# A change to a kernel

A Trainium2 kernel in Tile for eight cores. Each change is traced through the code before it is run; then its result is given, and at the end why.

## The inputs

From the reference program:

~~~python
D_MODEL = 1024
BATCH = 1
SEQ = 512
DEPTH = 1
CONV_WIDTH = 1024
CONV_K = 3
MLSTM_HEADS = 8
MLSTM_DQK = 128
MLSTM_DV = 128
MLSTM_CHUNK = 64
MLSTM_QK_W = MLSTM_HEADS * MLSTM_DQK
MLSTM_V_W = MLSTM_HEADS * MLSTM_DV
RMS_EPS = 1e-6
N_BRANCHES = 2
N_EXPERTS = 64
N_GROUPS = 8
TOPK_GROUPS = 4
GROUP_SCORE_TOPK = 2
TOP_K = 8
D_EXPERT = 256
D_SHARED = 256
ROUTED_SCALE = 2.5
PLE_DIM = 256
ALPHA = (2 * DEPTH) ** 0.25
BETA = (8 * DEPTH) ** -0.25
LN_EPS = 1e-5
IN_WIDTH = 3 * CONV_WIDTH + 2 * MLSTM_QK_W + 2 * MLSTM_V_W + 2 * MLSTM_HEADS + N_BRANCHES * D_MODEL
kernel_name = 'hybrid_conv_mlstm_moe_deepnorm'
_drawn_inputs = setup_float32
def setup_float32(seed: int = 0) -> dict:
    key = jax.random.key(0)
    ks = jax.random.split(key, 32)
    def nrm(k, shape, scale):
        return jax.random.normal(k, shape, jnp.float32) * scale
    H = MLSTM_HEADS
    return {
        'x': nrm(ks[0], (BATCH, SEQ, D_MODEL), 1.0),
        'p': nrm(ks[1], (DEPTH, BATCH, SEQ, PLE_DIM), 1.0),
        'w_in': nrm(ks[2], (DEPTH, D_MODEL, IN_WIDTH), D_MODEL ** -0.5),
        'conv_w': nrm(ks[3], (DEPTH, CONV_K, CONV_WIDTH), CONV_K ** -0.5),
        'b_igate': nrm(ks[4], (DEPTH, H), 0.1),
        'b_fgate': jnp.linspace(3.0, 6.0, H, dtype=jnp.float32)[None, :] + nrm(ks[5], (DEPTH, H), 0.1),
        'mlstm_norm_g': 1.0 + nrm(ks[6], (DEPTH, MLSTM_V_W), 0.02),
        'w_branch_a': nrm(ks[7], (DEPTH, CONV_WIDTH, D_MODEL), BETA * CONV_WIDTH ** -0.5),
        'w_branch_b': nrm(ks[8], (DEPTH, MLSTM_V_W, D_MODEL), BETA * MLSTM_V_W ** -0.5),
        'w_out': nrm(ks[9], (DEPTH, D_MODEL, D_MODEL), BETA * D_MODEL ** -0.5),
        'ln1_g': 1.0 + nrm(ks[10], (DEPTH, D_MODEL), 0.02),
        'ln1_b': nrm(ks[11], (DEPTH, D_MODEL), 0.02),
        'w_router': nrm(ks[12], (DEPTH, D_MODEL, N_EXPERTS), D_MODEL ** -0.5),
        'router_bias': nrm(ks[13], (DEPTH, N_EXPERTS), 0.01),
        'w_exp_gate': nrm(ks[14], (DEPTH, N_EXPERTS, D_MODEL, D_EXPERT), D_MODEL ** -0.5),
        'w_exp_up': nrm(ks[15], (DEPTH, N_EXPERTS, D_MODEL, D_EXPERT), D_MODEL ** -0.5),
        'w_exp_down': nrm(ks[16], (DEPTH, N_EXPERTS, D_EXPERT, D_MODEL), BETA * D_EXPERT ** -0.5),
        'w_sh_gate': nrm(ks[17], (DEPTH, D_MODEL, D_SHARED), D_MODEL ** -0.5),
        'w_sh_up': nrm(ks[18], (DEPTH, D_MODEL, D_SHARED), D_MODEL ** -0.5),
        'w_sh_down': nrm(ks[19], (DEPTH, D_SHARED, D_MODEL), BETA * D_SHARED ** -0.5),
        'w_ple_gate': nrm(ks[20], (DEPTH, D_MODEL, D_MODEL), D_MODEL ** -0.5),
        'w_ple_proj': nrm(ks[21], (DEPTH, PLE_DIM, D_MODEL), BETA * PLE_DIM ** -0.5),
        'ln2_g': 1.0 + nrm(ks[22], (DEPTH, D_MODEL), 0.02),
        'ln2_b': nrm(ks[23], (DEPTH, D_MODEL), 0.02),
    }
def setup_float32(seed=0):
    import zlib
    import numpy as np
    out = dict(_drawn_inputs(seed))
    spreads = {}
    factors = {'b_igate': 64.0, 'mlstm_norm_g': 4.488, 'ln2_g': 7.997, 'ln2_b': 8.225}
    for name, (base, spread) in spreads.items():
        noise = np.random.default_rng([zlib.crc32(name.encode()), seed]).standard_normal(out[name].shape)
        drawn = base * np.exp(spread * noise) if base else spread * noise
        out[name] = __import__('jax').numpy.asarray(drawn.astype(out[name].dtype))
    for name, factor in factors.items():
        out[name] = (out[name] * factor).astype(out[name].dtype)
    return out
def setup_inputs():
    return {k: jnp.asarray(v).astype(jnp.bfloat16) for k, v in setup_float32(0).items()}
~~~

## The kernel

This version passes the check below. Parts that the changes do not touch are left out, as marked.

~~~python
from concourse import mybir
import concourse.bass as bass
from concourse.libnrt import CoreAddress, get_dma_mask_from_physical, logical_to_physical_core_id
ACT = mybir.ActivationFunctionType
ALU = mybir.AluOpType
BF = mybir.dt.bfloat16
F32 = mybir.dt.float32
ALPHA = 2.0 ** 0.25
N_CORES = 8
CAP = 32
LIMIT = CAP
WINDOW = 4000
WOUT_TOP, BEFORE_MX, BEFORE_X1, AFTER_X1 = 6, 2, 7, 2
def input_shard_spec():
    sh = ("core_a", "core_b", "hbm")
    return {
        "conv_w": (None, None, sh),
        "b_igate": (None, sh),
        "b_fgate": (None, sh),
        "mlstm_norm_g": (None, sh),
        "w_branch_a": (None, None, sh),
        "w_branch_b": (None, None, sh),
        "w_exp_gate": (None, sh, None, None),
        "w_exp_up": (None, sh, None, None),
        "w_exp_down": (None, sh, None, None),
        "w_sh_gate": (None, None, sh),
        "w_sh_up": (None, None, sh),
        "w_sh_down": (None, sh, None),
        "w_ple_gate": (None, None, sh),
        "w_ple_proj": (None, None, sh),
    }
def kernel(tc, ins, outs):
    nc = tc.nc
    out = outs[0]
    G = [list(range(N_CORES))]
    pid = nc.sync.partition_id()
    vpid = nc.vector.partition_id()
    def sync_dep(later, earlier, why):
        tc.add_manual_dep(
            later.ins,
            earlier.ins.name,
            mybir.DependencyInfo(mybir.DependencyClass.Sync, mybir.DependencyReason.DATA),
            reason=why,
        )
    with tc.sbuf_pool(name="sb", bufs=1) as sb, tc.psum_pool(name="ps", bufs=8) as psp, tc.manual_schedule():
        def ps(shape, dt=F32, name="ps"):
            return psp.tile(shape, dt, name=name, tag="ps")
        pools = {"cur": sb}
        def P(shape, dt, name, tag=None):
            return sb.tile(shape, dt, name=name, tag=tag or name)
        mixctx = tc.sbuf_pool(name="mix", bufs=1)
        pools["cur"] = mixctx.__enter__()
        def T(shape, dt, name, tag=None, bufs=None):
            kw = {"bufs": bufs} if bufs else {}
            return pools["cur"].tile(shape, dt, name=name, tag=tag or name, **kw)
# ... lines 56 to 63 left out
        col = {CI: 0, CO: 1024, CV: 2048, Q: 3072, K: 4096, V: 5120, O: 6144, M0: 7184, M1: 8208}
        def load_win(b):
            nc.sync.dma_start(
                out=wvg[:, :, 0:128] if b == V else win[:, b],
                in_=ins["w_in"][0, :, bass.ds(pid * 128 + col[b], 128)].rearrange("(k p) c -> p k c", p=128),
            )
# ... lines 70 to 90 left out
        lnp = {}
        def load_ln(nm):
            lnp[nm] = P([128, 512], BF, nm)
            for f in range(2):
                load(lnp[nm][64 * f:64 * f + 64, :], ins[nm][0, 512 * f:512 * f + 512].partition_broadcast(64))
        chain = []
        behind, pending = [], []
        window = [WINDOW]
        def load(out, in_, ns=120):
            d = nc.sync.dma_start(out=out, in_=in_)
            if pending:
                sync_dep(d, pending.pop(), "leave the queue to the exchange")
            total = ns
            for before, ns_before in reversed(chain):
                if total + ns_before > window[0]:
                    sync_dep(d, before, "keep few loads in flight")
                    break
                total += ns_before
            chain.append((d, ns))
        psb = T([128, 4, 256], BF, "psb")
        load(psb[:], ins["p"][0, 0].rearrange("(p t) c -> p t c", t=4), 760)
        wpp = P([128, 2, 128], BF, "wpp")
        load(wpp[:], ins["w_ple_proj"][0].rearrange("(k p) c -> p k c", p=128))
        load_ln("ln1_g")
        load_ln("ln1_b")
        wrb = P([128, 8, 64], BF, "wrb")
        load(wrb[:].rearrange("p (f c) e -> p f c e", f=2), ins["w_router"][0].rearrange("(f p c) e -> p f c e", f=2, c=4), 370)
        rbb = P([64, 64], BF, "rbb")
        load(rbb[:], ins["router_bias"][0].partition_broadcast(64))
        xres = P([128, 512], BF, "xres")
        for f in range(2):
            load(xres[64 * f:64 * f + 64, :], x[0, bass.ds(pid * 64, 64), 512 * f:512 * f + 512])
        wout = P([128, 8, 1024], BF, "wout", tag="big16")
        def load_wout(qs):
            for q in qs:
                load(wout[:, q], ins["w_out"][0, 128 * q:128 * q + 128], 790)
        load_wout(range(WOUT_TOP))
        wpg = P([128, 8, 128], BF, "wpg")
        wsgu = P([128, 2, 8, 32], BF, "wsgu")
        wg = P([128, 8, 8, 256], BF, "wg")
        wu = P([128, 8, 8, 256], BF, "wu")
        wd = P([128, 8, 2, 1024], BF, "wd")
        wsd = P([128, 1024], BF, "wsd")
        todo = []
        for e in range(8):
            for dst, src in ((wg, "w_exp_gate"), (wu, "w_exp_up"), (wd, "w_exp_down")):
                for h in range(2):
                    if dst is wd:
                        todo.append((wd[:, e, h], ins[src][0, e, 128 * h:128 * h + 128]))
                    else:
                        todo.append((dst[:, e, 4 * h:4 * h + 4], ins[src][0, e].rearrange("(p k) c -> p k c", k=8)[:, 4 * h:4 * h + 4]))
        def load_experts(n):
            for _ in range(min(n, len(todo))):
                d, src = todo.pop(0)
                load(d, src, 790)
        marks = P([1, 8], F32, "marks")
        def mark():
            behind.append(nc.gpsimd.memset(marks[:, len(behind) % 8:len(behind) % 8 + 1], 0.0))
            pending.append(behind[-1])
        ident = P([128, 128], BF, "ident")
        identf = P([128, 128], F32, "identf")
        alphaI = P([128, 2, 128], BF, "alphaI")
        trii = P([128, 128], F32, "trii")
        tris = P([128, 128], BF, "tris")
        onesf = P([128, 128], F32, "onesf")
        pair = P([128, 128], F32, "pair")
        iota = P([128, CAP], F32, "iota")
        iota8 = P([1, 8], F32, "iota8")
        nc.gpsimd.iota(iota8[:], pattern=[[1, 8]], base=0, channel_multiplier=0, allow_small_or_imprecise_dtypes=True)
        half_m = P([128, 1], F32, "half_m")
        warm_in = P([128, 512], BF, "warm_in")
# ... lines 162 to 167 left out
        nc.vector.memset(warm_in[:], 0.0)
        nc.gpsimd.memset(half_m[:], -0.5)
        nc.gpsimd.memset(onesf[:], 1.0)
        nc.scalar.preload_act_table_set("natural_log_exp_and_others")
# ... lines 172 to 181 left out
        nc.vector.scalar_tensor_tensor(out=alphaI[:, 1, :], in0=identf[:], scalar=ALPHA, in1=alphaI[:, 0, :], op0=ALU.mult, op1=ALU.subtract)
        def warm(n, cols=512):
            p = ps([128, 512], name="warm")
            for _ in range(n):
                nc.tensor.matmul(out=p[:, 0:cols], lhsT=ident[:], rhs=warm_in[:, 0:cols], start=True, stop=True)
        warm(5)
        def bcast(dst, src, stream=0, **kw):
            with tc.collective(replica_groups=G, shared_outs=[dst], sems=1, stream=stream) as cc:
                inc = cc.remote_dma_broadcast_einops(dst, src, remote_sem=cc.sems[0], **kw)
                cc.wait_inc(cc.sems[0], inc, acquire=[dst])
# ... lines 192 to 231 left out
        po = ps([128, 4, 128])
        def zo(i):
            for k in range(8):
                nc.tensor.matmul(out=po[:, i, :], lhsT=xT[:, k, 128 * i:128 * i + 128], rhs=win[:, O, k, :], start=(k == 0), stop=(k == 7))
# ... lines 236 to 252 left out
        nc.scalar.copy(ogt[:], po[:])
        def zT(b):
            p = ps([128, 512])
            for k in range(8):
                nc.tensor.matmul(out=p[:], lhsT=win[:, b, k, :], rhs=xT[:, k, :], start=(k == 0), stop=(k == 7))
            return p
# ... lines 259 to 262 left out
        D = []
        for i in range(4):
            Di = T([128, 512 - 128 * i], BF, f"D{i}")
            nc.scalar.activation(Di[:], pM[:, 128 * i:512], ACT.Exp, scale=-1.0, bias=av[:, i:i + 1])
            nc.gpsimd.affine_select(out=Di[:, 0:128], in_=Di[:, 0:128], pattern=[[1, 128]], compare_op=ALU.is_ge, fill=0.0, base=0, channel_multiplier=-1)
            D.append(Di)
        cwf = T([128, 3], F32, "cwf")
        nc.gpsimd.tensor_copy(cwf[:], cw[:])
        nc.vector.tensor_tensor(out=u[:, 2:514], in0=zT(CV)[:], in1=cit[:], op=ALU.mult)
        cvt = T([128, 512], F32, "cvt")
        nc.vector.tensor_scalar(out=cvt[:], in0=u[:, 0:512], scalar1=cwf[:, 0:1], scalar2=None, op0=ALU.mult)
        nc.vector.scalar_tensor_tensor(out=cvt[:], in0=u[:, 1:513], scalar=cwf[:, 1:2], in1=cvt[:], op0=ALU.mult, op1=ALU.add)
        nc.vector.scalar_tensor_tensor(out=cvt[:], in0=u[:, 2:514], scalar=cwf[:, 2:3], in1=cvt[:], op0=ALU.mult, op1=ALU.add)
        kT = T([128, 512], BF, "kT")
        nc.vector.tensor_copy(kT[:], zT(K)[:])
        qT = T([128, 512], BF, "qT")
        nc.scalar.mul(qT[:], zT(Q)[:], 128.0 ** -0.5)
        nc.scalar.activation(ogt[:], ogt[:], ACT.Tanh, scale=0.5)
        rbf = P([64, 64], F32, "rbf")
        nc.gpsimd.tensor_copy(rbf[:], rbb[:])
        ng2 = T([128, 128], F32, "ng2")
        nc.gpsimd.tensor_scalar(out=ng2[:], in0=ngb[:], scalar1=0.5, scalar2=None, op0=ALU.mult)
        pco = ps([128, 512])
        def part(p, b, ks):
            for k in ks:
                nc.tensor.matmul(out=p[:], lhsT=win[:, b, k, :], rhs=xT[:, k, :], start=(k == 0), stop=(k == 7))
        part(pco, CO, range(0, 4))
        W = []
        for i in range(4):
# ... lines 292 to 294 left out
            nc.vector.tensor_tensor(out=Wi[:], in0=pS[:], in1=D[i][:], op=ALU.mult)
            W.append(Wi)
        pMt = ps([128, 4])
        for i in range(4):
            nc.tensor.matmul(out=pMt[:, i:i + 1], lhsT=Mr[:, 128 * i:128 * i + 128], rhs=onesf[0:1, 0:1], start=True, stop=True)
        enm = T([128, 4], F32, "enm")
        nc.vector.tensor_tensor(out=enm[:], in0=pMt[:], in1=Fc[:], op=ALU.add)
        nc.scalar.activation(enm[:], enm[:], ACT.Exp, scale=-1.0)
        part(pco, CO, range(4, 8))
        nc.gpsimd.tensor_scalar(out=ogt[:], in0=ogt[:], scalar1=1.0, scalar2=None, op0=ALU.add)
        nc.gpsimd.tensor_tensor(out=ogt[:], in0=ogt[:], in1=ng2[:].unsqueeze(1).to_broadcast([128, 4, 128]), op=ALU.mult)
        pnd = [ps([128, 2, 129]), ps([128, 2, 129])]
        for j in range(4):
            for i in range(j + 1):
                nc.tensor.matmul(out=pnd[j // 2][:, j % 2, :], lhsT=W[i][:, 128 * (j - i):128 * (j - i) + 128], rhs=va[:, i, :], start=(i == 0), stop=(i == j))
        yaT = T([128, 512], BF, "yaT")
        nc.vector.tensor_tensor(out=yaT[:], in0=pco[:], in1=cvt[:], op=ALU.mult)
        ybT = T([128, 512], BF, "ybT", tag="cit")
        gt0 = T([128, 512], BF, "gt0")
        gt1 = T([128, 512], BF, "gt1")
        inc = ccb.remote_dma_broadcast_einops(yaA[:], yaT[:], remote_sem=ccb.sems[0], repeat="R (p k) f -> S (R p) k f", sizes={"k": 8})
        ccb.wait_inc(ccb.sems[0], inc, acquire=[yaA[:]])
        mark()
        load_wout(range(WOUT_TOP, WOUT_TOP + 1))
        pm1 = ps([128, 512])
        part(pm1, M1, range(8))
        ssq = T([128, 4], F32, "ssq")
        junk = T([128, 128], F32, "junk")
        den = T([128, 4], F32, "den")
        t2 = T([128, 4], F32, "t2")
        for h in range(2):
            nc.scalar.activation(den[:, 2 * h:2 * h + 2], pnd[h][:, :, 128], ACT.Abs)
        for j in range(4):
            nc.scalar.activation(junk[:], pnd[j // 2][:, j % 2, 0:128], ACT.Square, scale=128.0 ** -0.5, accum_out=ssq[:, j:j + 1])
        nc.vector.tensor_tensor(out=den[:], in0=den[:], in1=enm[:], op=ALU.max)
        nc.vector.scalar_tensor_tensor(out=t2[:], in0=den[:], scalar=1e-6, in1=den[:], op0=ALU.mult, op1=ALU.mult)
        nc.vector.tensor_tensor(out=t2[:], in0=t2[:], in1=ssq[:], op=ALU.add)
        sc = T([128, 4], F32, "sc")
        nc.gpsimd.tensor_tensor(out=sc[:], in0=t2[:], in1=half_m[:].to_broadcast([128, 4]), op=ALU.pow)
        nc.scalar.activation(gt1[:], pm1[:], ACT.Tanh, scale=0.5)
        pm0 = ps([128, 512])
# ... lines 336 to 350 left out
        inc = ccb.remote_dma_broadcast_einops(ybA, ybT[:], remote_sem=ccb.sems[1], repeat="R (p k) f -> S (R p) k f", sizes={"k": 8})
        ccb.wait_inc(ccb.sems[1], inc, acquire=[ybA])
        cxb.__exit__(None, None, None)
        mxA = T([128, 8, 64], BF, "mxA")
        x1A = P([128, 8, 1024], BF, "x1big", tag="big16b")[:, 0:4, :]
        gA = P([128, 4, 8], BF, "gA")
        cx = tc.collective(replica_groups=G, shared_outs=[mxA[:], x1A, gA[:]], sems=3, stream=1)
        cc = cx.__enter__()
        mark()
        load_wout(range(WOUT_TOP + 1, 8))
        load(wpg[:], ins["w_ple_gate"][0].rearrange("(p k) c -> p k c", k=8), 760)
        load(wsgu[:, 0], ins["w_sh_gate"][0].rearrange("(p k) c -> p k c", k=8), 180)
        load(wsgu[:, 1], ins["w_sh_up"][0].rearrange("(p k) c -> p k c", k=8), 180)
        load_experts(BEFORE_MX)
        for g in (gt0, gt1):
            nc.gpsimd.tensor_scalar(out=g[:], in0=g[:], scalar1=0.5, scalar2=0.5, op0=ALU.mult, op1=ALU.add)
        mxa = T([128, 512], F32, "mxa", tag="f0")
        nc.vector.tensor_tensor(out=mxa[:], in0=gt0[:], in1=pA[:], op=ALU.mult)
        pgb = ps([128, 2, 4, 128], BF)
        for n, nm in enumerate(("ln1_g", "ln1_b")):
            for c in range(4):
                nc.tensor.transpose(out=pgb[:, n, c, :], in_=lnp[nm][:].rearrange("q (p c) -> q c p", c=4)[:, c, :], identity=ident[:])
        gbT = T([128, 2, 4, 2, 64], BF, "gbT", tag="gbT")
        nc.scalar.copy(gbT[:].rearrange("p n c f q -> p (n c f q)"), pgb[:].rearrange("p n c q -> p (n c q)"))
        wrg = P([128, 8, 64], F32, "wrg")
        for f in range(2):
            nc.vector.tensor_tensor(
                out=wrg[:, 4 * f:4 * f + 4, :], in0=wrb[:, 4 * f:4 * f + 4, :],
                in1=gbT[:, 0, :, f, :], op=ALU.mult)
        ph = [ps([128, 256]), ps([128, 256])]
        for h in range(2):
            for f in range(2):
                for n in range(2):
                    nc.tensor.matmul(out=ph[h][64 * f:64 * f + 64, :], lhsT=alphaI[:, n, 64 * f:64 * f + 64], rhs=xres[:, 256 * h:256 * h + 256], start=(n == 0), stop=False)
        mxb = T([128, 512], F32, "mxb", tag="f1")
        mx = T([128, 512], BF, "mx", tag="kT")
        pB = [ps([128, 256]), ps([128, 256])]
        for h in range(2):
            for k in range(8):
                nc.tensor.matmul(out=pB[h][:], lhsT=wb[:, k, :], rhs=ybA[:, k, 256 * h:256 * h + 256], start=(k == 0), stop=(k == 7))
        for h in range(2):
            hs = slice(256 * h, 256 * h + 256)
            nc.vector.tensor_tensor(out=mxb[:, hs], in0=gt1[:, hs], in1=pB[h][:], op=ALU.mult)
            nc.vector.tensor_tensor(out=mx[:, hs], in0=mxa[:, hs], in1=mxb[:, hs], op=ALU.add)
        inc = cc.remote_dma_broadcast_einops(mxA[:], mx[:], remote_sem=cc.sems[0], rearrange="R q (S a) -> S q R a")
        cc.wait_inc(cc.sems[0], inc, acquire=[mxA[:]])
        mark()
        load_experts(BEFORE_X1)
        pT = T([128, 2, 4, 128], BF, "pT")
        ppt = ps([128, 2, 4, 128], BF)
        for kk in range(2):
            for t in range(4):
                nc.tensor.transpose(out=ppt[:, kk, t, :], in_=psb[:, t, 128 * kk:128 * kk + 128], identity=ident[:])
        nc.scalar.copy(pT[:], ppt[:])
        psum_gb = ps([64, 2, 64])
        for n in range(2):
            for f in range(2):
                for c in range(4):
                    nc.tensor.matmul(out=psum_gb[:, n, :], lhsT=gbT[:, n, c, f, :], rhs=wrb[:, 4 * f + c, :], start=(f == 0 and c == 0), stop=(f == 1 and c == 3))
        gbw = P([64, 2, 64], F32, "gbw")
        nc.vector.tensor_scalar(out=gbw[:, 0, :], in0=psum_gb[:, 0, :], scalar1=-1.0, scalar2=None, op0=ALU.mult)
        nc.vector.tensor_copy(gbw[:, 1, :], psum_gb[:, 1, :])
        ppj = ps([128, 4, 128])
        for t in range(4):
            for kk in range(2):
                nc.tensor.matmul(out=ppj[:, t, :], lhsT=pT[:, kk, t, :], rhs=wpp[:, kk, :], start=(kk == 0), stop=(kk == 1))
        ppr = P([128, 4, 128], F32, "ppr")
        nc.scalar.mul(ppr[:], ppj[:], 0.5)
        for h in range(2):
            for k in range(8):
                for f in range(2):
                    lo = 512 * f + 256 * h
                    nc.tensor.matmul(out=ph[h][64 * f:64 * f + 64, :], lhsT=mxA[:, k, :], rhs=wout[:, k, lo:lo + 256], start=False, stop=(k == 7))
        mixctx.__exit__(None, None, None)
        moectx = tc.sbuf_pool(name="moe", bufs=1, reuse_waits="tile")
        pools["cur"] = moectx.__enter__()
        def norm_stats(pin, tagp):
            pmm = ps([128, 2], name="pmm")
            nc.tensor.matmul(out=pmm[:], lhsT=onesf[0:1, :], rhs=eps[:], start=True, stop=False)
            st = T([128, len(pin), 6], F32, tagp + "st")
            for n in range(len(pin)):
                nc.vector.bn_stats(out=st[:, n, :], in_=pin[n])
            mv = T([128, 2], F32, tagp + "mv")
            nc.vector.bn_aggr(out=mv[:], in_=st[:])
            nc.vector.scalar_tensor_tensor(out=mv[:, 1:2], in0=mv[:, 0:1], scalar=mv[:, 0:1], in1=mv[:, 1:2], op0=ALU.mult, op1=ALU.add)
            nc.tensor.matmul(out=pmm[:], lhsT=pair[:], rhs=mv[:], start=False, stop=True)
            mm = T([128, 2], F32, tagp + "mm")
            nc.vector.tensor_copy(mm[:], pmm[:])
            va_ = T([128, 1], F32, tagp + "va")
            nc.vector.scalar_tensor_tensor(out=va_[:], in0=mm[:, 0:1], scalar=mm[:, 0:1], in1=mm[:, 1:2], op0=ALU.mult, op1=ALU.subtract, reverse1=True)
            rs = T([128, 1], F32, tagp + "rs")
            nc.gpsimd.tensor_tensor(out=rs[:], in0=va_[:], in1=half_m[:], op=ALU.pow)
            return mm, rs
        def norm_half(h, c, out, pin, pieces, mm, rs, g, b):
            for n, (c0, w) in enumerate(pieces):
                if c0 // 256 == h:
                    hs = slice(c0, c0 + w)
                    nc.vector.scalar_tensor_tensor(out=c[:, hs], in0=pin[n], scalar=mm[:, 0:1], in1=g[:, hs], op0=ALU.subtract, op1=ALU.mult)
            hs = slice(256 * h, 256 * h + 256)
            nc.vector.scalar_tensor_tensor(out=out[:, hs], in0=c[:, hs], scalar=rs[:], in1=b[:, hs], op0=ALU.mult, op1=ALU.add)
        r1 = T([128, 512], F32, "r1")
        pxt = ps([128, 4, 128])
        xrT = T([128, 4, 128], F32, "xrT")
        pin1 = [ph[0][:], ph[1][:]]
        mm1, rs1 = norm_stats(pin1, "n1")
        for h in range(2):
            nc.scalar.copy(r1[:, 256 * h:256 * h + 256], ph[h][:])
        for c in range(4):
            nc.tensor.transpose(out=pxt[:, c, :], in_=r1[:].rearrange("q (p c) -> q c p", c=4)[:, c, :], identity=identf[:])
        nc.scalar.copy(xrT[:], pxt[:])
        warm(3)
        plg = ps([64, 64])
        for c in range(4):
            for f in range(2):
                nc.tensor.matmul(out=plg[:], lhsT=xrT[:, c, 64 * f:64 * f + 64], rhs=wrg[:, 4 * f + c, :], start=(c == 0 and f == 0), stop=(c == 3 and f == 1))
        c1 = T([128, 512], F32, "n1c")
        x1 = T([128, 512], F32, "x1")
        x1b = T([128, 512], BF, "x1b")
        inc = 0
        for h in range(2):
            hs = slice(256 * h, 256 * h + 256)
            norm_half(h, c1, x1b, pin1, ((0, 256), (256, 256)), mm1, rs1, lnp["ln1_g"], lnp["ln1_b"])
            for f in range(2):
                lo = 512 * f + 256 * h
                inc += cc.remote_dma_broadcast_einops(
                    x1A[:, :, lo:lo + 256], x1b[64 * f:64 * f + 64, hs], remote_sem=cc.sems[1],
                    repeat="R (p t) f -> S (R p) t f", sizes={"t": 4})
        cc.wait_inc(cc.sems[1], inc, acquire=[x1A])
        mark()
        load_experts(AFTER_X1)
        lg = T([64, 64], F32, "lg")
        nc.vector.scalar_tensor_tensor(out=lg[:], in0=gbw[:, 0, :], scalar=mm1[0:64, 0:1], in1=plg[:], op0=ALU.mult, op1=ALU.add)
        nc.vector.scalar_tensor_tensor(out=lg[:], in0=lg[:], scalar=rs1[0:64, :], in1=gbw[:, 1, :], op0=ALU.mult, op1=ALU.add)
        sco = T([64, 64], F32, "sco")
        nc.scalar.activation(sco[:], lg[:], ACT.Tanh, scale=0.5)
        nc.vector.tensor_scalar(out=sco[:], in0=sco[:], scalar1=0.5, scalar2=0.5, op0=ALU.mult, op1=ALU.add)
        sel = T([64, 64], F32, "sel")
        nc.vector.tensor_tensor(out=sel[:], in0=sco[:], in1=rbf[:], op=ALU.add)
        srt = T([64, 8, 8], F32, "srt")
        for g in range(8):
            nc.vector.max(out=srt[:, g, :], in_=sel[:, 8 * g:8 * g + 8])
        gsc = T([64, 8], F32, "gsc")
        nc.vector.tensor_tensor(out=gsc[:], in0=srt[:, :, 0], in1=srt[:, :, 1], op=ALU.add)
        gso = T([64, 8], F32, "gso")
        nc.vector.max(out=gso[:], in_=gsc[:])
        gpen = T([64, 8], F32, "gpen")
        nc.vector.tensor_scalar(out=gpen[:], in0=gsc[:], scalar1=gso[:, 3:4], scalar2=-1.0e30, op0=ALU.is_lt, op1=ALU.mult)
        selm = T([64, 8, 8], F32, "selm")
        nc.vector.tensor_tensor(out=selm[:], in0=sel[:].rearrange("p (g e) -> p g e", g=8), in1=gpen[:].unsqueeze(2).to_broadcast([64, 8, 8]), op=ALU.add)
        top = T([64, 8], F32, "top")
        nc.vector.max(out=top[:], in_=selm[:].rearrange("p g e -> p (g e)"))
        wsel = T([64, 64], F32, "wsel")
        nc.vector.scalar_tensor_tensor(out=wsel[:], in0=selm[:].rearrange("p g e -> p (g e)"), scalar=top[:, 7:8], in1=sco[:], op0=ALU.is_ge, op1=ALU.mult)
        wsum = T([64, 1], F32, "wsum")
        nc.vector.reduce_sum(out=wsum[:], in_=wsel[:], axis=mybir.AxisListType.X)
        wrec = T([64, 1], F32, "wrec")
        nc.vector.reciprocal(wrec[:], wsum[:])
        gat = T([64, 64], BF, "gat")
        nc.vector.tensor_scalar(out=gat[:], in0=wsel[:], scalar1=wrec[:], scalar2=2.5, op0=ALU.mult, op1=ALU.mult)
        inc = cc.remote_dma_broadcast_einops(gA[:], gat[:], remote_sem=cc.sems[2], rearrange="R (p t) (S e) -> S (R p) t e", sizes={"t": 4})
        cc.wait_inc(cc.sems[2], inc, acquire=[gA[:]])
        mark()
        load_experts(6)
        for t in range(4):
            load(wsd[32 * t:32 * t + 32, :], ins["w_sh_down"][0])
        load_ln("ln2_g")
        load_ln("ln2_b")
        load_experts(48)
        cx.__exit__(None, None, None)
        warm(9)
        x1T = T([128, 8, 4, 128], BF, "x1T", tag="c8")
        for t in range(4):
            pt = ps([128, 8, 128], BF)
            for k in range(8):
                nc.tensor.transpose(out=pt[:, k, :], in_=x1A[:, t, :].rearrange("p (d k) -> p k d", k=8)[:, k, :], identity=ident[:])
            nc.vector.tensor_copy(x1T[:, 0:5, t, :], pt[:, 0:5])
            nc.scalar.copy(x1T[:, 5:8, t, :], pt[:, 5:8])
        ppg = ps([128, 4, 128])
        def ple_gate(ts):
            for t in ts:
                for k in range(8):
                    nc.tensor.matmul(out=ppg[:, t, :], lhsT=x1T[:, k, t, :], rhs=wpg[:, k, :], start=(k == 0), stop=(k == 7))
        ple_gate((0,))
        msk = T([128, 4, 8], BF, "msk")
        nc.vector.tensor_scalar(out=msk[:], in0=gA[:], scalar1=0.0, scalar2=None, op0=ALU.is_gt)
        ppos = ps([128, 64])
        nc.tensor.matmul(out=ppos[:, 0:32], lhsT=tris[:], rhs=msk[:].rearrange("p t e -> p (t e)"), start=True, stop=True)
        nc.tensor.matmul(out=ppos[0:1, 32:64], lhsT=ones_b[:], rhs=msk[:].rearrange("p t e -> p (t e)"), start=True, stop=True)
        ple_gate((1, 2))
        GT = T([128, 9, 128], BF, "GT")
        pos = T([128, 32], F32, "pos")
        nc.vector.scalar_tensor_tensor(out=pos[:], in0=ppos[:, 0:32], scalar=1.0, in1=msk[:].rearrange("p t e -> p (t e)"), op0=ALU.add, op1=ALU.mult)
        count = T([1, 32], F32, "count")
        nc.scalar.copy(count[:], ppos[0:1, 32:64])
        S = T([128, 32, CAP], BF, "S")
        SW = T([128, 32, CAP], BF, "SW")
        for t in range(4):
            sl = slice(8 * t, 8 * t + 8)
            nc.vector.tensor_tensor(
                out=S[:, sl, :], in0=iota[:].unsqueeze(1).to_broadcast([128, 8, CAP]),
                in1=pos[:, sl].unsqueeze(2).to_broadcast([128, 8, CAP]), op=ALU.is_equal)
            nc.gpsimd.tensor_tensor(
                out=SW[:, sl, :], in0=S[:, sl, :],
                in1=gA[:, t, :].unsqueeze(2).to_broadcast([128, 8, CAP]), op=ALU.mult)
        xe = P([128, 8, 4, 256], BF, "xe", tag="big16")
        n_ev = 0
        for tp in range(2):
            for k in range(8):
                pg = ps([128, 2, 256])
                for tt in range(2):
                    t = 2 * tp + tt
                    nc.tensor.matmul(out=pg[:, tt, :], lhsT=x1A[:, t, :].rearrange("p (d k) -> p k d", k=8)[:, k, :], rhs=S[:, 8 * t:8 * t + 8, :].rearrange("p e c -> p (e c)"), start=True, stop=True)
                eng = nc.vector.tensor_copy if n_ev % 2 == 1 and n_ev != 15 else nc.scalar.copy
                n_ev += 1
                eng(xe[:, k, 2 * tp:2 * tp + 2, :], pg[:])
        ple_gate((3,))
        plt = T([128, 4, 128], F32, "plt")
        nc.scalar.activation(plt[:], ppg[:], ACT.Tanh, scale=0.5)
        psh = ps([128, 2, 128])
        for gu in range(2):
            for k in range(8):
                for t in range(4):
                    nc.tensor.matmul(out=psh[32 * t:32 * t + 32, gu, :], lhsT=wsgu[:, gu, k, :], rhs=x1T[:, k, t, :], start=(k == 0), stop=(k == 7))
        shs = T([128, 128], F32, "shs")
        nc.scalar.activation(shs[:], psh[:, 0, :], ACT.Silu)
        nc.vector.tensor_tensor(out=GT[:, 8, :], in0=shs[:], in1=psh[:, 1, :], op=ALU.mult)
        nc.vector.scalar_tensor_tensor(out=x1[:], in0=c1[:], scalar=rs1[:], in1=lnp["ln1_b"][:], op0=ALU.mult, op1=ALU.add)
        ple = T([128, 4, 128], BF, "ple")
        nc.vector.scalar_tensor_tensor(out=ple[:], in0=plt[:], scalar=1.0, in1=ppr[:], op0=ALU.add, op1=ALU.mult)
        pleA = T([64, 8, 128], BF, "pleA")
        bcast(pleA[:], ple[:], rearrange="R (S p) t c -> S (p t) R c", sizes={"t": 4})
        oe = P([128, 8, 1024], BF, "oe", tag="big16b")
        r2 = T([128, 512], F32, "r2")
        def gate_up(e):
            pgu = ps([128, 2, 2, 4, CAP])
            for gu, w in ((0, wg), (1, wu)):
                for f in range(2):
                    for k in range(8):
                        nc.tensor.matmul(out=pgu[:, gu, f], lhsT=w[:, e, k, 128 * f:128 * f + 128], rhs=xe[:, k, :, CAP * e:CAP * e + CAP], start=(k == 0), stop=(k == 7))
            sg = T([128, 2, 128], BF, "sg", bufs=2)
            nc.scalar.activation(sg[:], pgu[:, 0].rearrange("p f t c -> p f (t c)"), ACT.Silu)
            hT = T([128, 2, 128], BF, "hT", bufs=2)
            nc.vector.tensor_tensor(out=hT[:], in0=sg[:], in1=pgu[:, 1].rearrange("p f t c -> p f (t c)"), op=ALU.mult)
            return hT
        def down(e, hT):
            for hf in range(2):
                pd = ps([128, 512])
                for f in range(2):
                    nc.tensor.matmul(out=pd[:], lhsT=hT[:, f, :], rhs=wd[:, e, f, 512 * hf:512 * hf + 512], start=(f == 0), stop=(f == 1))
                eng = nc.vector.tensor_copy if hf == 0 else nc.scalar.copy
                eng(oe[:, e, 512 * hf:512 * hf + 512], pd[:])
        def crowded():
            yy = P([128, 4, 1024], F32, "yy", tag="big16")
            gres = T([128, 4, 8], F32, "gres")
# ... lines 605 to 609 left out
            with tc.If(n_over > 0):
# ... lines 611 to 626 left out
                with tc.For_i(0, n_over) as i:
                    e = nc.values_load(which[:, bass.ds(i, 1)], min_val=0, max_val=7)
                    for f in range(2):
                        pgx, pux = banks[2 * f:2 * f + 2]
                        for w, pp in ((wg, pgx), (wu, pux)):
                            for k in range(8):
                                nc.tensor.matmul(out=pp[:], lhsT=w[:, bass.ds(e, 1), k, 128 * f:128 * f + 128].squeeze(1), rhs=x1T[:, k].rearrange("p t c -> p (t c)"), start=(k == 0), stop=(k == 7))
                        nc.scalar.activation(sgx[:], pgx[:], ACT.Silu)
                        nc.vector.tensor_tensor(out=hx[:, :, f].rearrange("p j (t c) -> p t j c", t=4), in0=sgx[:].rearrange("p (t j c) -> p t j c", t=4, j=4), in1=pux[:].rearrange("p (t j c) -> p t j c", t=4, j=4), op=ALU.mult)
                    for j in range(4):
                        for hf in range(2):
                            pd = banks[(2 * j + hf) % 4]
                            for f in range(2):
                                nc.tensor.matmul(out=pd[:], lhsT=hx[:, j, f], rhs=wd[:, bass.ds(e, 1), f, 512 * hf:512 * hf + 512].squeeze(1), start=(f == 0), stop=(f == 1))
                            ys = yy[:, j, 512 * hf:512 * hf + 512]
                            nc.vector.scalar_tensor_tensor(out=ys, in0=pd[:], scalar=g2[:, j, bass.ds(e, 1)], in1=ys, op0=ALU.mult, op1=ALU.add)
                nc.vector.tensor_copy(oe[:, 0:4, :], yy[:])
                nc.vector.memset(GT[:, 0:4, :], 0.0)
                for t in range(4):
                    ts = slice(32 * t, 32 * t + 32)
                    for j in range(4):
                        nc.vector.tensor_copy(GT[ts, j, 32 * j:32 * j + 32], ident[ts, ts])
        prev = gate_up(0)
        for e in range(1, 8):
            cur = gate_up(e)
            if e == 7:
                crowded()
            down(e - 1, prev)
            prev = cur
            if e == 1:
                pGT = ps([128, 8, 128], BF)
                for ee in range(8):
# ... lines 659 to 661 left out
            if e == 2:
                ppl = ps([128, 512])
                for f in range(2):
                    nc.tensor.matmul(out=ppl[64 * f:64 * f + 64, :], lhsT=ident[0:64, 0:64], rhs=pleA[:, 4 * f:4 * f + 4, :].rearrange("p r c -> p (r c)"), start=True, stop=True, tile_position=(0, 64 * f))
                nc.vector.scalar_tensor_tensor(out=r2[:], in0=x1[:], scalar=ALPHA, in1=ppl[:], op0=ALU.mult, op1=ALU.add)
            if e == 3:
                full = T([1, 8], F32, "full")
                nc.vector.tensor_reduce(out=full[:], in_=count[:].rearrange("p (t e) -> p e t", t=4), axis=mybir.AxisListType.X, op=ALU.max)
                over = T([1, 9], F32, "over")
                nc.vector.tensor_scalar(out=over[:, 0:8], in0=full[:], scalar1=LIMIT + 0.5, scalar2=None, op0=ALU.is_gt)
# ... lines 672 to 681 left out
        fin = T([128, 8, 512], BF, "fin", tag="c8")
# ... lines 683 to 685 left out
        for n, (c0, w) in enumerate(pieces):
            py = [ps([128, 2, w], name=f"py{n}{t}") for t in range(4)]
            def cols(a):
                return a.rearrange("p (h f) -> p h f", h=2)[:, :, c0:c0 + w]
            for e in range(9):
# ... lines 691 to 716 left out
        for h in range(2):
            norm_half(h, c2, o2, pin2, pieces, mm2, rs2, lnp["ln2_g"], lnp["ln2_b"])
        for arm in tc.SwitchCoreId([mybir.EngineType.Pool]):
            rank = arm.logical % 8
            chip = [logical_to_physical_core_id(arm.logical - rank + r, arm.node_id_4) for r in range(8)]
            to = CoreAddress.from_physical(chip[0])
            for h in range(2):
                hs = slice(256 * h, 256 * h + 256)
                cc.remote_dma(
                    fin[:, rank, hs], o2[:, hs], remote_sem=cc.sems[4 + h], pid=to.pnc, routing_id=arm.pa.rid,
                    dma_engine_mask=get_dma_mask_from_physical(chip[rank], chip[0]))
            if rank == 0:
                total = sum(get_dma_mask_from_physical(c, chip[0]).bit_count() for c in chip)
                for h in range(2):
                    cc.wait_inc(cc.sems[4 + h], total, acquire=[fin[:, :, 256 * h:256 * h + 256]])
        cx.__exit__(None, None, None)
        with tc.If(pid == 0):
            for h in range(2):
                hs = slice(256 * h, 256 * h + 256)
                for f in range(2):
                    nc.sync.dma_start(
                    out=out[0].rearrange("(r q) (f c) -> q r f c", r=8, f=2)[:, :, f, hs],
                    in_=fin[64 * f:64 * f + 64, :, hs])
        moectx.__exit__(None, None, None)
~~~

## The check

Each version is built for the chip and then run in the instruction-level simulator with its race detector on. The run must end, and the outputs must be finite and agree with the reference within bounds. A version can fail by a data race, a semaphore race, a deadlock, NaN or inf, wrong values, a read of memory that it has not written, or a refusal by the build. The simulator fills memory that was never written with NaN and refuses most reads of bytes that still belong to an earlier tile. Tile gives a tile its slot at its first write; tiles of one tag take their slots in the order in which the code first writes them, while other ready work may be reordered; a deadlock over slots is found when the kernel is built.

## Change 1, to the kernel above

~~~diff
--- before.py
+++ after.py
@@ -10,7 +10,7 @@
 CAP = 32
 LIMIT = CAP
 WINDOW = 4000
-WOUT_TOP, BEFORE_MX, BEFORE_X1, AFTER_X1 = 6, 2, 7, 2
+WOUT_TOP, BEFORE_MX, BEFORE_X1, AFTER_X1 = 7, 2, 7, 3
 def input_shard_spec():
     sh = ("core_a", "core_b", "hbm")
     return {
@@ -111,20 +111,25 @@
         load(psb[:], ins["p"][0, 0].rearrange("(p t) c -> p t c", t=4), 760)
         wpp = P([128, 2, 128], BF, "wpp")
         load(wpp[:], ins["w_ple_proj"][0].rearrange("(k p) c -> p k c", p=128))
-        load_ln("ln1_g")
-        load_ln("ln1_b")
-        wrb = P([128, 8, 64], BF, "wrb")
-        load(wrb[:].rearrange("p (f c) e -> p f c e", f=2), ins["w_router"][0].rearrange("(f p c) e -> p f c e", f=2, c=4), 370)
-        rbb = P([64, 64], BF, "rbb")
-        load(rbb[:], ins["router_bias"][0].partition_broadcast(64))
-        xres = P([128, 512], BF, "xres")
-        for f in range(2):
-            load(xres[64 * f:64 * f + 64, :], x[0, bass.ds(pid * 64, 64), 512 * f:512 * f + 512])
         wout = P([128, 8, 1024], BF, "wout", tag="big16")
         def load_wout(qs):
             for q in qs:
                 load(wout[:, q], ins["w_out"][0, 128 * q:128 * q + 128], 790)
-        load_wout(range(WOUT_TOP))
+        wrb = P([128, 8, 64], BF, "wrb")
+        rbb = P([64, 64], BF, "rbb")
+        xres = P([128, 512], BF, "xres")
+        load_wout((0,))
+        load_ln("ln1_g")
+        load_wout((1,))
+        load_ln("ln1_b")
+        load_wout((2,))
+        load(wrb[:].rearrange("p (f c) e -> p f c e", f=2), ins["w_router"][0].rearrange("(f p c) e -> p f c e", f=2, c=4), 370)
+        load_wout((3,))
+        for f in range(2):
+            load(xres[64 * f:64 * f + 64, :], x[0, bass.ds(pid * 64, 64), 512 * f:512 * f + 512])
+        load_wout((4,))
+        load(rbb[:], ins["router_bias"][0].partition_broadcast(64))
+        load_wout(range(5, WOUT_TOP))
         wpg = P([128, 8, 128], BF, "wpg")
         wsgu = P([128, 2, 8, 32], BF, "wsgu")
         wg = P([128, 8, 8, 256], BF, "wg")
@@ -144,8 +149,8 @@
                 d, src = todo.pop(0)
                 load(d, src, 790)
         marks = P([1, 8], F32, "marks")
-        def mark():
-            behind.append(nc.gpsimd.memset(marks[:, len(behind) % 8:len(behind) % 8 + 1], 0.0))
+        def mark(after=None):
+            behind.append(after or nc.gpsimd.memset(marks[:, len(behind) % 8:len(behind) % 8 + 1], 0.0))
             pending.append(behind[-1])
         ident = P([128, 128], BF, "ident")
         identf = P([128, 128], F32, "identf")
@@ -278,8 +283,6 @@
         qT = T([128, 512], BF, "qT")
         nc.scalar.mul(qT[:], zT(Q)[:], 128.0 ** -0.5)
         nc.scalar.activation(ogt[:], ogt[:], ACT.Tanh, scale=0.5)
-        rbf = P([64, 64], F32, "rbf")
-        nc.gpsimd.tensor_copy(rbf[:], rbb[:])
         ng2 = T([128, 128], F32, "ng2")
         nc.gpsimd.tensor_scalar(out=ng2[:], in0=ngb[:], scalar1=0.5, scalar2=None, op0=ALU.mult)
         pco = ps([128, 512])
@@ -315,7 +318,7 @@
         inc = ccb.remote_dma_broadcast_einops(yaA[:], yaT[:], remote_sem=ccb.sems[0], repeat="R (p k) f -> S (R p) k f", sizes={"k": 8})
         ccb.wait_inc(ccb.sems[0], inc, acquire=[yaA[:]])
         mark()
-        load_wout(range(WOUT_TOP, WOUT_TOP + 1))
+        load_wout(range(WOUT_TOP, 8))
         pm1 = ps([128, 512])
         part(pm1, M1, range(8))
         ssq = T([128, 4], F32, "ssq")
@@ -357,13 +360,14 @@
         cx = tc.collective(replica_groups=G, shared_outs=[mxA[:], x1A, gA[:]], sems=3, stream=1)
         cc = cx.__enter__()
         mark()
-        load_wout(range(WOUT_TOP + 1, 8))
         load(wpg[:], ins["w_ple_gate"][0].rearrange("(p k) c -> p k c", k=8), 760)
         load(wsgu[:, 0], ins["w_sh_gate"][0].rearrange("(p k) c -> p k c", k=8), 180)
         load(wsgu[:, 1], ins["w_sh_up"][0].rearrange("(p k) c -> p k c", k=8), 180)
         load_experts(BEFORE_MX)
         for g in (gt0, gt1):
             nc.gpsimd.tensor_scalar(out=g[:], in0=g[:], scalar1=0.5, scalar2=0.5, op0=ALU.mult, op1=ALU.add)
+        rbf = P([64, 64], F32, "rbf")
+        nc.gpsimd.tensor_copy(rbf[:], rbb[:])
         mxa = T([128, 512], F32, "mxa", tag="f0")
         nc.vector.tensor_tensor(out=mxa[:], in0=gt0[:], in1=pA[:], op=ALU.mult)
         pgb = ps([128, 2, 4, 128], BF)
@@ -391,10 +395,10 @@
         for h in range(2):
             hs = slice(256 * h, 256 * h + 256)
             nc.vector.tensor_tensor(out=mxb[:, hs], in0=gt1[:, hs], in1=pB[h][:], op=ALU.mult)
-            nc.vector.tensor_tensor(out=mx[:, hs], in0=mxa[:, hs], in1=mxb[:, hs], op=ALU.add)
+            last = nc.vector.tensor_tensor(out=mx[:, hs], in0=mxa[:, hs], in1=mxb[:, hs], op=ALU.add)
         inc = cc.remote_dma_broadcast_einops(mxA[:], mx[:], remote_sem=cc.sems[0], rearrange="R q (S a) -> S q R a")
         cc.wait_inc(cc.sems[0], inc, acquire=[mxA[:]])
-        mark()
+        mark(last)
         load_experts(BEFORE_X1)
         pT = T([128, 2, 4, 128], BF, "pT")
         ppt = ps([128, 2, 4, 128], BF)
@@ -410,12 +414,6 @@
         gbw = P([64, 2, 64], F32, "gbw")
         nc.vector.tensor_scalar(out=gbw[:, 0, :], in0=psum_gb[:, 0, :], scalar1=-1.0, scalar2=None, op0=ALU.mult)
         nc.vector.tensor_copy(gbw[:, 1, :], psum_gb[:, 1, :])
-        ppj = ps([128, 4, 128])
-        for t in range(4):
-            for kk in range(2):
-                nc.tensor.matmul(out=ppj[:, t, :], lhsT=pT[:, kk, t, :], rhs=wpp[:, kk, :], start=(kk == 0), stop=(kk == 1))
-        ppr = P([128, 4, 128], F32, "ppr")
-        nc.scalar.mul(ppr[:], ppj[:], 0.5)
         for h in range(2):
             for k in range(8):
                 for f in range(2):
@@ -453,11 +451,17 @@
         xrT = T([128, 4, 128], F32, "xrT")
         pin1 = [ph[0][:], ph[1][:]]
         mm1, rs1 = norm_stats(pin1, "n1")
+        ppj = ps([128, 4, 128])
+        for t in range(4):
+            for kk in range(2):
+                nc.tensor.matmul(out=ppj[:, t, :], lhsT=pT[:, kk, t, :], rhs=wpp[:, kk, :], start=(kk == 0), stop=(kk == 1))
         for h in range(2):
             nc.scalar.copy(r1[:, 256 * h:256 * h + 256], ph[h][:])
         for c in range(4):
             nc.tensor.transpose(out=pxt[:, c, :], in_=r1[:].rearrange("q (p c) -> q c p", c=4)[:, c, :], identity=identf[:])
         nc.scalar.copy(xrT[:], pxt[:])
+        ppr = P([128, 4, 128], F32, "ppr")
+        nc.scalar.mul(ppr[:], ppj[:], 0.5)
         warm(3)
         plg = ps([64, 64])
         for c in range(4):
@@ -502,18 +506,19 @@
         wsel = T([64, 64], F32, "wsel")
         nc.vector.scalar_tensor_tensor(out=wsel[:], in0=selm[:].rearrange("p g e -> p (g e)"), scalar=top[:, 7:8], in1=sco[:], op0=ALU.is_ge, op1=ALU.mult)
         wsum = T([64, 1], F32, "wsum")
-        nc.vector.reduce_sum(out=wsum[:], in_=wsel[:], axis=mybir.AxisListType.X)
+        last = nc.vector.reduce_sum(out=wsum[:], in_=wsel[:], axis=mybir.AxisListType.X)
         wrec = T([64, 1], F32, "wrec")
         nc.vector.reciprocal(wrec[:], wsum[:])
         gat = T([64, 64], BF, "gat")
         nc.vector.tensor_scalar(out=gat[:], in0=wsel[:], scalar1=wrec[:], scalar2=2.5, op0=ALU.mult, op1=ALU.mult)
         inc = cc.remote_dma_broadcast_einops(gA[:], gat[:], remote_sem=cc.sems[2], rearrange="R (p t) (S e) -> S (R p) t e", sizes={"t": 4})
         cc.wait_inc(cc.sems[2], inc, acquire=[gA[:]])
-        mark()
+        mark(last)
         load_experts(6)
-        for t in range(4):
-            load(wsd[32 * t:32 * t + 32, :], ins["w_sh_down"][0])
+        load(wsd[0:32, :], ins["w_sh_down"][0])
+        load_experts(2)
         load_ln("ln2_g")
+        load_experts(2)
         load_ln("ln2_b")
         load_experts(48)
         cx.__exit__(None, None, None)
@@ -530,13 +535,13 @@
             for t in ts:
                 for k in range(8):
                     nc.tensor.matmul(out=ppg[:, t, :], lhsT=x1T[:, k, t, :], rhs=wpg[:, k, :], start=(k == 0), stop=(k == 7))
-        ple_gate((0,))
+        ple_gate((0, 1))
         msk = T([128, 4, 8], BF, "msk")
         nc.vector.tensor_scalar(out=msk[:], in0=gA[:], scalar1=0.0, scalar2=None, op0=ALU.is_gt)
         ppos = ps([128, 64])
         nc.tensor.matmul(out=ppos[:, 0:32], lhsT=tris[:], rhs=msk[:].rearrange("p t e -> p (t e)"), start=True, stop=True)
         nc.tensor.matmul(out=ppos[0:1, 32:64], lhsT=ones_b[:], rhs=msk[:].rearrange("p t e -> p (t e)"), start=True, stop=True)
-        ple_gate((1, 2))
+        ple_gate((2, 3))
         GT = T([128, 9, 128], BF, "GT")
         pos = T([128, 32], F32, "pos")
         nc.vector.scalar_tensor_tensor(out=pos[:], in0=ppos[:, 0:32], scalar=1.0, in1=msk[:].rearrange("p t e -> p (t e)"), op0=ALU.add, op1=ALU.mult)
@@ -563,7 +568,6 @@
                 eng = nc.vector.tensor_copy if n_ev % 2 == 1 and n_ev != 15 else nc.scalar.copy
                 n_ev += 1
                 eng(xe[:, k, 2 * tp:2 * tp + 2, :], pg[:])
-        ple_gate((3,))
         plt = T([128, 4, 128], F32, "plt")
         nc.scalar.activation(plt[:], ppg[:], ACT.Tanh, scale=0.5)
         psh = ps([128, 2, 128])
@@ -646,6 +650,8 @@
                     ts = slice(32 * t, 32 * t + 32)
                     for j in range(4):
                         nc.vector.tensor_copy(GT[ts, j, 32 * j:32 * j + 32], ident[ts, ts])
+        for t in range(1, 4):
+            nc.gpsimd.tensor_copy(wsd[32 * t:32 * t + 32, :], wsd[0:32, :])
         prev = gate_up(0)
         for e in range(1, 8):
             cur = gate_up(e)
@@ -730,11 +736,11 @@
                 for h in range(2):
                     cc.wait_inc(cc.sems[4 + h], total, acquire=[fin[:, :, 256 * h:256 * h + 256]])
         cx.__exit__(None, None, None)
-        with tc.If(pid == 0):
-            for h in range(2):
+        for h in range(2):
+            with tc.If(pid == 0):
                 hs = slice(256 * h, 256 * h + 256)
                 for f in range(2):
                     nc.sync.dma_start(
-                    out=out[0].rearrange("(r q) (f c) -> q r f c", r=8, f=2)[:, :, f, hs],
-                    in_=fin[64 * f:64 * f + 64, :, hs])
+                        out=out[0].rearrange("(r q) (f c) -> q r f c", r=8, f=2)[:, :, f, hs],
+                        in_=fin[64 * f:64 * f + 64, :, hs])
         moectx.__exit__(None, None, None)
~~~

### Trace

1. The diff, in order.
 - Constants: `WOUT_TOP` 6→7, `AFTER_X1` 2→3.
 - Top loads: `wout` (tag `big16`) is interleaved with `ln1_g`, `ln1_b`, `wrb`, `xres`, `rbb`.
 - `mark(after=None)` may push a given instruction instead of a Pool memset.
 - `rbf` copy moves from before `ng2` to after the `gt0`/`gt1` affine.
 - `wout` tail: `range(WOUT_TOP, 8)` after the first exchange; the second tail load goes.
 - `mark(last)` after `mx` (VectorE add) and after `gat` (`reduce_sum`).
 - `ppj`/`ppr` move from before `mixctx.__exit__` to after `norm_stats`.
 - `wsd`: one 32-row load, then three Pool copies before `gate_up(0)`; `load_experts(2)` twice among the `ln2` loads.
 - `ple_gate` grouping (0,1),(2,3).
 - Final store: one `If` becomes one per half.

2. Are all eight `wout` slices loaded once? Top: 0, 1, 2, 3, 4, then `range(5, 7)` = 5, 6. Tail: `range(7, 8)` = 7. Each slice is 1024 bf16 columns. The reader `rhs=wout[:, k, lo:lo + 256]` runs k = 0..7, all written. First writes under `big16` remain `wout`, then `xe`, then `yy`. `load` is defined above and `load_wout` precedes its first call. Covered.

3. Are the reordered small tiles written before being read? `wrb` is written by its load before `wrg`; `xres` by two 64-row loads before the `ph` matmuls; `rbb` by a load before the moved `tensor_copy(rbf[:], rbb[:])`. The first reader of `rbf` is `sel`, far below. `rbf` is a `P` tile, so it outlives the mix pool. The Pool copy is SBUF to SBUF, so the rule in the Trainium skill's GPSIMD Engine Reference that GpSimd has no PSUM access is not touched.

4. Can `mark(last)` close a cycle on the sync queue? `pending.pop()` makes the next load wait for `last`. First case: `last` is the h = 1 write of `mx`, needing `mxa`, `gt1`, `pB[1]`, thus `ybA` and `wb`. The printed inputs are earlier in trace order than `load_experts(BEFORE_X1)`. Second case: `reduce_sum` needs `wsel`, `sco`, `lg`, `rbf`, `gbw`; `wrb` and `rbb` are top loads, and `plg` needs `wout` slices 0..7, issued before the second mark's loads. The VectorE instruction never waits for the load it gates. Each `mark` is followed by at least one `load`, so `pending` empties: slice 7 takes the first, `wpg` the next. The `marks` column is `len(behind) % 8`, at most 7, in range.

5. Do the expert loads still sum up? `todo` holds 8·3·2 = 48 entries. Takes: 2, 7, 3, 6, 2, 2, leaving 26; `load_experts(48)` takes `min(48, 26)`. All 48 go out. Destinations `wg`, `wu`, `wd` have their own tags, so an earlier issue frees nothing belonging to another tile.

6. Is `wsd` complete before its use? The DMA writes rows 0–31. The copies read `wsd[0:32, :]` and write 32–63, 64–95, 96–127. Their sources were written by a DMA, not by the previous Pool copy, and no copy reads what another wrote. So the skill's GPSIMD warning about one core reading partitions another core just wrote does not bite between them. Each copy reads one tensor with 32 partitions, starting at 0, and writes at 32, 64 or 96; the skill does not state a ban on different input and output starts for such a copy. Values equal the four identical loads. The consumer lies in left-out lines (after 691), which cannot be checked, but the copies precede that loop in the code, and Tile follows the write to the read. The Pool queue waits there for a load that no later Pool instruction gates: the last `mark` is earlier. No cycle.

7. Do the PSUM slots hold for `ppj`? First-write order at the new place: `pmm`, `ppj`, `pxt`, `warm`, `plg`; `pxt` is created earlier but first written by the transposes. With `ph[0]`, `ph[1]` alive this is seven of eight banks, even if nothing is freed meanwhile. `pB`, `ppt` and `psum_gb` end with VectorE or ScalarE reads already issued. ScalarE runs `r1`, `xrT`, then `ppr`; TensorE runs `ppj`, transposes, `warm`, `plg`. The transposes wait for `r1`, which waits only for `ph`. `ppr` needs `ppj`, already issued. Its reader `ple` comes much later.

8. `ppj` reads `lhsT=pT[:, kk, t, :]`, and `pT = T(...)` was taken while `pools["cur"]` was the mix pool. The read now stands after `mixctx.__exit__` and after `moectx` opens with `reuse_waits="tile"`. Can a moe tile overwrite `pT` first? Before `ppj` in trace order only the statistics tiles are written: `n1st` 48 bytes, `n1mv`, `n1mm`, `n1va`, `n1rs`, under 80 bytes in all. `r1` is written after `ppj`. `pT` occupies 2048 bytes and is among the last tiles created in mix, after the multi-kilobyte early ones.

9. What if a statistics tile did lie on `pT`? If it were `n1st` or `n1mv`, its write would then wait for `ppj`, while `ppj` stands on TensorE behind the second `pmm` matmul, which needs `mv`: a cycle. That needs overlap with a late mix tile by under 80 bytes of the earliest moe tiles, and the mix layout is partly left out. Later tiles that cover `pT` are held by the wait per tile, because a tile's release depends on all its accessors, `ppj` included. If the builder forbids use after exit, it refuses instead; the printed lines do not show that. This is the one exposed place.

10. Does the `ple_gate` regrouping change sums? Tiles t = 0..3 each run k = 0..7 once, in disjoint columns of `ppg`, one group finishing before the next begins. The `first_mm` clearing of a bank's bits, described in the skill's PSUM page, then harms no open group. `plt` reads after all four.

11. The final store: h = 0 and h = 1 each have their own `If`, with f = 0, 1 inside; four DMAs, same sources and destinations. The acquires on both halves of `fin` precede `cx.__exit__`. Nothing new is unordered.

12. Weighing: no certain fault appears. The riskiest new access is the read of `pT` after `mixctx.__exit__`; it is closed by `reuse_waits="tile"`, with `pT` still unoverwritten when `ppj` reads it. A refusal or a slot deadlock there remains the main doubt. The forecast is a pass.

Verdict before the run: it passes the check (chance of passing: 60 in 100).

### Result

The version deadlocked.

~~~text
concourse.bass_interp.DeadlockException: Deadlock detected!
Core 0, ins I-684, BassTilePoolBoundary (release boundary of pool mix) from kernel.py::422 deadlocked waiting for instruction I-707, InstMatmult from kernel.py::457 to complete in instruction I-684
Core 0, ins I-684, BassTilePoolBoundary (release boundary of pool mix) from kernel.py::422 deadlocked waiting for instruction I-708, InstMatmult from kernel.py::457 to complete in instruction I-684
Core 0, ins I-684, BassTilePoolBoundary (release boundary of pool mix) from kernels/tile_
~~~

## Trying a fix

Line 422 of the failing version is `mixctx.__exit__(None, None, None)`, which emits I-684, the release boundary of pool mix. Line 457 is the moved `ppj` matmul; I-707 and I-708 come from it. The message is cut in its third entry. The matmul reads `pT`, created by `T(...)` in mix, so the boundary waits for these accessors. Under `tc.manual_schedule()` they stand on TensorE behind the second `pmm` matmul, which needs the moe tile `mv`, and likely cannot start until I-684 has passed: a cycle that does not need a statistics tile on the bytes of `pT`, unlike step 9's. The change's move of `ppj` below `norm_stats` set it off. A repair can let `pT` outlive mix while `ppj` stays put. `wpp` and `ppr` are already `P` tiles, so `pT` alone needs `P`; no other printed mix tile is newly read after the exit.

~~~diff
--- before.py
+++ after.py
@@ -401,5 +401,5 @@
         mark(last)
         load_experts(BEFORE_X1)
-        pT = T([128, 2, 4, 128], BF, "pT")
+        pT = P([128, 2, 4, 128], BF, "pT")
         ppt = ps([128, 2, 4, 128], BF)
         for kk in range(2):
~~~

With `pT` in `sb`, the boundary of mix has no reader behind it, and `ppj` can run after the second `pmm` matmul. Mix loses 2048 bytes per partition and `sb` gains them, so the peak grows only if the moe pool is the larger; with tile sizes left out, that it still fits is a guess. The PSUM order is unchanged, with seven banks at most. A fault in left-out lines or in the moved `wsd` copies could still appear. Chance of passing: 85 in 100.

The patched version passed the check.

The run confirms that moving `pT` to `sb` removes the deadlock and that both pools still fit; it does not show which wait held the `ppj` matmuls, and the patched version was not run on a chip. The patch cures the fault for the check. `ppj` keeps its new place; 2048 bytes stay taken after mix closes. The forecast guessed at left-out tile sizes, and its "seven banks at most" counts only `ph` through `plg`.

## Why change 1 failed

A tile's release depends on all its accessors, and a pool's release boundary waits for its tiles' accessors, even for those that stand after it in the code. The failing run's message shows such a wait. Before the change `ppj` stood before `mixctx.__exit__(None, None, None)`, so every printed reader of `pT` came before the boundary. What held the matmuls in turn is not printed; likely the moe tiles `n1st` and `n1mv`, through the second `pmm` matmul.

On a chip. The build stops while the instructions are being ordered, so no program exists and nothing reaches a chip.

The trace in hindsight. Step 8 found the place, "The read now stands after `mixctx.__exit__`", and asked only whether a moe tile could overwrite `pT`. Step 9 then described nearly the likely cycle, through the second `pmm` matmul and `mv`, but made it depend on a statistics tile lying on the bytes of `pT`. The untested assumption was that `reuse_waits="tile"` on moe leaves no wait on the release of mix as a whole. The 2048 bytes of `pT` are right; the sum under 80 bytes counts only data (72 bytes), while the five slots, each padded to a multiple of 32 bytes in a partition, take 192. Both are beside the point.

Step 3 checked pool lifetime for `rbf` and noted that a `P` tile outlives the mix pool; the same test on `pT`, made by `T` while `pools["cur"]` was mix, would have raised the fault, and in the patched version `pT` meets it. Step 12 repeats the false closing. Step 7 says that `r1` "waits only for `ph`"; that is too strong, because `r1` is a moe tile and its first write can also wait for the release of mix. Step 5's counts (48 expert loads, 26 left) hold.

To carry over. When a change moves a block past a pool's exit, list each tile the block reads or writes and the pool that made it; an access to the closed pool's tile after the exit can make its release boundary wait on an instruction that comes behind it.
